# A change to a kernel

A Trainium2 kernel in Tile for eight cores. Each change is traced through the code before it is run; then its result is given, and at the end why.

## The inputs

From the reference program:

~~~python
D_MODEL = 2048
BATCH = 1
SEQ = 256
DEPTH = 1
RET_HEADS = 4
RET_HEAD_DIM = 256
RET_WIDTH = RET_HEADS * RET_HEAD_DIM
RET_CHUNK = 128
RET_ROPE_THETA = 10000.0
MOBA_HEADS = 8
MOBA_HEAD_DIM = 128
MOBA_WIDTH = MOBA_HEADS * MOBA_HEAD_DIM
MOBA_BLOCK = 256
MOBA_TOPK = 3
MOBA_Q_CHUNK = 64
ROPE_THETA = 500000.0
ROT_DIM = MOBA_HEAD_DIM // 4
D_FF = 5632
CONV_WIDTH = 3
EPS = 1e-6
IN_SIZES = (RET_WIDTH, RET_WIDTH, RET_WIDTH, RET_WIDTH,
            MOBA_WIDTH, MOBA_WIDTH, MOBA_WIDTH,
            D_MODEL, D_MODEL)
IN_TOTAL = sum(IN_SIZES)
kernel_name = "hybrid_retention_moba_convffn"
_drawn_inputs = setup_float32
def setup_float32(seed: int = 0) -> dict:
    key = jax.random.key(0)
    ks = jax.random.split(key, 14)
    f32 = jnp.float32
    def normal(k, shape, scale):
        return jax.random.normal(k, shape, f32) * scale
    def gain(k, shape):
        return 1.0 + 0.05 * jax.random.normal(k, shape, f32)
    return {
        "x": jax.random.normal(ks[0], (BATCH, SEQ, D_MODEL), f32),
        "attn_norm_w": gain(ks[1], (DEPTH, D_MODEL)),
        "w_in": normal(ks[2], (DEPTH, D_MODEL, IN_TOTAL), D_MODEL ** -0.5),
        "ret_norm_w": gain(ks[3], (DEPTH, RET_WIDTH)),
        "w_ret_up": normal(ks[4], (DEPTH, RET_WIDTH, D_MODEL), RET_WIDTH ** -0.5),
        "w_moba_up": normal(ks[5], (DEPTH, MOBA_WIDTH, D_MODEL), MOBA_WIDTH ** -0.5),
        "w_out": normal(ks[6], (DEPTH, D_MODEL, D_MODEL), D_MODEL ** -0.5),
        "ffn_norm_w": gain(ks[7], (DEPTH, D_MODEL)),
        "w_ffn_up": normal(ks[8], (DEPTH, D_MODEL, 2 * D_FF), D_MODEL ** -0.5),
        "conv_w": normal(ks[9], (DEPTH, CONV_WIDTH, 2 * D_FF), CONV_WIDTH ** -0.5),
        "conv_b": normal(ks[10], (DEPTH, 2 * D_FF), 0.01),
        "w_ffn_down": normal(ks[11], (DEPTH, D_FF, D_MODEL), D_FF ** -0.5),
        "final_norm_w": gain(ks[12], (D_MODEL,)),
    }
def setup_float32(seed=0):
    import zlib
    import numpy as np
    out = dict(_drawn_inputs(seed))
    spreads = {}
    factors = {'ret_norm_w': 3.491, 'conv_b': 8.0}
    for name, (base, spread) in spreads.items():
        noise = np.random.default_rng([zlib.crc32(name.encode()), seed]).standard_normal(out[name].shape)
        drawn = base * np.exp(spread * noise) if base else spread * noise
        out[name] = __import__('jax').numpy.asarray(drawn.astype(out[name].dtype))
    for name, factor in factors.items():
        out[name] = (out[name] * factor).astype(out[name].dtype)
    return out
def setup_inputs():
    return {k: jnp.asarray(v).astype(jnp.bfloat16) for k, v in setup_float32(0).items()}
~~~

## The kernel

This version passes the check below.

~~~python
import math
from contextlib import ExitStack
import ml_dtypes
import numpy as np
from concourse import bass, mybir
from concourse.libnrt import PhysicalAddress, logical_to_physical_core_id
from concourse.kernels.custom_comms.operand import DstId, remote_transfer
BF = mybir.dt.bfloat16
F32 = mybir.dt.float32
F16 = mybir.dt.float16
ACTF = mybir.ActivationFunctionType
ALU = mybir.AluOpType
AX = mybir.AxisListType
EPS = 1e-6
GROUPS = [list(range(8))]
CORES = ("core_a", "core_b", "hbm")
def input_shard_spec():
    return {
        "w_ret_up": (None, None, CORES),
        "w_moba_up": (None, None, CORES),
        "w_out": (None, None, CORES),
        "w_ffn_down": (None, CORES, None),
        "ret_norm_w": (None, CORES),
        "ffn_norm_w": (None, CORES),
        "final_norm_w": (CORES,),
    }
def _tables():
    pos = np.arange(256, dtype=np.float32)
    f = np.float32(10000.0) ** (-np.arange(0, 256, 2, dtype=np.float32) / np.float32(256))
    ang = (pos[:, None] * f[None, :]).T
    cos, sin = np.cos(ang).astype(np.float32), np.sin(ang).astype(np.float32)
    f2 = np.float32(500000.0) ** (-np.arange(0, 32, 2, dtype=np.float32) / np.float32(32))
    ang2 = (pos[:, None] * f2[None, :]).T
    c2, s2 = np.cos(ang2).astype(np.float32), np.sin(ang2).astype(np.float32)
    rotm = np.concatenate([np.concatenate([c2, c2], 0), np.concatenate([-s2, s2], 0)], 1)
    perm = np.zeros((32, 32), np.float32)
    for m in range(32):
        perm[(m + 16) % 32, m] = 1.0
    i = np.arange(128, dtype=np.float64)
    dec = np.zeros((4, 128, 256), np.float64)
    for h in range(4):
        lg = np.log1p(-np.exp2(-5.0 - h))
        d = i[None, :] - i[:, None]
        diag = np.where(d >= 0, np.exp(lg * np.maximum(d, 0)), 0.0)
        dec[h, :, 0:128] = diag
        dec[h, :, 128:256] = np.exp(lg * (128 + d))
    dec /= 16.0
    tri = np.where(i[None, :] <= i[:, None], 0.0, -1e30)
    return cos, sin, rotm.astype(np.float32), perm, dec.astype(np.float32).reshape(512, 256), tri
def _phys(arm):
    base = arm.logical - arm.logical % 8
    return [logical_to_physical_core_id(base + r, arm.node_id_4 & 1, trn_type="TRN2") for r in range(8)]
def kernel(tc, ins, outs):
    with ExitStack() as es:
        _body(es, tc, ins, outs[0])
def _body(es, tc, ins, out):
    nc = tc.nc
    FR = mybir.dt.float32r
    sb = es.enter_context(tc.sbuf_pool(name="sb", bufs=1))
    big = es.enter_context(tc.sbuf_pool(name="big", bufs=1))
    tmp = es.enter_context(tc.sbuf_pool(name="tmp", bufs=2))
    psp = es.enter_context(tc.psum_pool(name="psp", bufs=8))
    PE, V, S, G, SP = nc.tensor, nc.vector, nc.scalar, nc.gpsimd, nc.sync
    ET = mybir.EngineType
    def T(name, shape, dt=BF):
        return sb.tile(shape, dt, name=name)
    def bank(name, shape, dt=F32):
        return psp.tile(shape, dt, name=name, tag="b")
    def after(inst, target):
        tc.add_manual_dep(inst.ins, target.ins.name, mybir.DependencyInfo(mybir.DependencyClass.Sync, mybir.DependencyReason.DATA))
    cos, sin, rotm, perm, dec, tri = _tables()
    eye = np.eye(128, dtype=np.float32)
    d_idb = nc.inline_tensor(np.concatenate([eye, tri], 1).astype(ml_dtypes.bfloat16), name="c_idb")
    d_rope = nc.inline_tensor((0.25 * np.concatenate([cos, sin], axis=1)).astype(np.float16), name="c_rope")
    d_rotm = nc.inline_tensor(rotm.astype(np.float16), name="c_rotm")
    d_perm = nc.inline_tensor(perm.astype(ml_dtypes.bfloat16), name="c_perm")
    d_dec = nc.inline_tensor((16.0 * dec).astype(np.float16), name="c_dec")
    x = ins["x"][0]
    w_in = ins["w_in"][0].rearrange("(k p) c -> p k c", p=128)
    w_up = ins["w_ffn_up"][0].rearrange("(k p) c -> p k c", p=128)
    Q1 = T("Q1", [128, 2, 256])
    K1 = T("K1", [128, 2, 256])
    VV = T("VV", [128, 2, 2, 128])
    RG = T("RG", [128, 2, 128])
    MQ = T("MQ", [128, 256])
    MK = T("MK", [128, 256])
    ag1r = T("ag1r", [128, 8, 256])
    ag1m = T("ag1m", [128, 8, 256])
    ag2 = [T(f"ag2_{t}", [128, 8, 2, 128]) for t in range(2)]
    ag3 = [T(f"ag3_{t}", [128, 8, 2, 128]) for t in range(2)]
    MV = T("MV", [128, 2, 128])
    agss = T("agss", [128, 8, 2], F32)
    ag5s = [T(f"ag5s_{t}", [128, 8, 3], F32) for t in range(2)]
    shared = [MV, Q1, K1, VV, RG, MQ, MK, ag1r, ag1m, *ag2, *ag3, agss, *ag5s]
    cc = es.enter_context(tc.collective(replica_groups=GROUPS, shared_outs=[t[:] for t in shared], sems=24))
    sems = list(cc.sems)
    es.enter_context(tc.manual_schedule(engines={ET.PE, ET.SP, ET.Activation, ET.DVE, ET.Pool}))
    wz = T("wz", [128, 128])
    V.memset(wz[:], 0.0)
    vt = T("vt", [128, 128])
    cvt = T("cvt", [128, 768])
    V.memset(vt[:], 0.0)
    V.memset(cvt[:], 0.0)
    def warm(n):
        wm = bank("wm", [128, 128])
        for i in range(n):
            PE.matmul(wm[:], wz[:], wz[:], start=True, stop=True)
    warm(26)
    idt = T("idt", [128, 2, 128])
    idb, trib = idt[:, 0, :], idt[:, 1, :]
    xs = big.tile([128, 2, 2048], BF, name="xs", tag="xs")
    def load_x(q, t, h):
        q.dma_start(out=xs[:, t, h * 1024:(h + 1) * 1024], in_=x[t * 128:(t + 1) * 128, h * 1024:(h + 1) * 1024])
    load_x(SP, 0, 0)
    S.dma_start(out=idt[:], in_=d_idb[:, :].rearrange("p (a c) -> p a c", a=2))
    wact = T("wact", [128, 1], F32)
    S.activation(out=wact[:], in_=wz[:, 0:1], func=ACTF.Exp)
    pidv = V.partition_id()
    pidg = G.partition_id()
    WIN = 3
    hist = []
    def load(out_, in_, hold=None, win=WIN):
        d = SP.dma_start(out=out_, in_=in_)
        if win and len(hist) >= win:
            after(d, hist[-win])
        if hold is not None:
            after(d, hold)
        hist.append(d)
        return d
    load_x(S, 1, 0)
    S.dma_start(out=vt[0:16, :], in_=ins["attn_norm_w"][0].rearrange("(k c) -> k c", c=128))
    pid = SP.partition_id()
    par = pid % 2
    wbig = big.tile([128, 3, 16, 256], BF, name="wbig", tag="wbig")
    w1, w2, w3 = wbig[:, 0], wbig[:, 1], wbig[:, 2]
    off = pid * 128 + par * 896
    def load_w(w, o, js=range(4)):
        for j in js:
            ks = slice(4 * j, 4 * j + 4)
            load(w[:, ks, :], w_in[:, ks, bass.ds(o, 256)], win=None)
    load_w(w3, off + 4096, (0, 1))
    load_w(w1, off, (0, 1))
    load_x(SP, 0, 1)
    load_x(SP, 1, 1)
    load_w(w3, off + 4096, (2, 3))
    load_w(w1, off, (2, 3))
    idf = T("idf", [128, 128], FR)
    V.tensor_copy(out=idf[:], in_=idb)
    rotm_t = T("rotm", [32, 2, 256], F16)
    prm = wz
    ropeh = T("ropeh", [128, 2, 256], F16)
    SP.dma_start(out=ropeh[:], in_=d_rope[:, :].rearrange("p (a t) -> p a t", a=2))
    load_w(w2, off + 2048)
    dect = T("dect", [128, 256], F16)
    SP.dma_start(out=dect[:], in_=d_dec[bass.ds((pid // 2) * 128, 128), :])
    wmv = T("wmv", [128, 8, 256])
    xh = w3[:, 0:8, :]
    mvs = w3[:, 8:10, :].rearrange("p h (t c) -> p h t c", t=2)
    small = []
    wgr = T("wgr", [128, 16, 256])
    wgm = T("wgm", [128, 16, 256])
    small.append(lambda: SP.dma_start(out=cvt[8:9, 0:128], in_=ins["ret_norm_w"][:, :]))
    small.append(lambda: SP.dma_start(out=cvt[9:11, 0:128], in_=ins["ffn_norm_w"][0].rearrange("(k c) -> k c", c=128)))
    cw, cb = ins["conv_w"][0], ins["conv_b"]
    ca, cbo = pid * 704, pid * 704 + 5632
    xo = T("xo", [128, 2, 256])
    for s in range(4):
        row = (cw[s:s + 1] if s < 3 else cb)[0].rearrange("(h c) -> h c", h=2)
        small.append(lambda s=s, row=row: SP.dma_start(out=cvt[2 * s:2 * s + 2, 0:704], in_=row[:, bass.ds(ca, 704)]))
    def smalls(n):
        for _ in range(min(n, len(small))):
            small.pop(0)()
    def stream(w, src, n):
        step = w.shape[1] // n
        for j in range(n):
            ks = slice(step * j, step * j + step)
            load(w[:, ks, :], src(ks))
            smalls(1)
    wmu = T("wmu", [128, 8, 256])
    wru = T("wru", [128, 8, 256])
    for j in range(2):
        load(wmv[:, 4 * j:4 * j + 4, :], w_in[:, bass.ds(par * 8 + 4 * j, 4), bass.ds((pid - par) * 128 + 6144, 256)])
    stream(wgr, lambda ks: w_in[:, ks, bass.ds(pid * 256 + 7168, 256)], 4)
    stream(wgm, lambda ks: w_in[:, ks, bass.ds(pid * 256 + 9216, 256)], 4)
    stream(wmu, lambda ks: ins["w_moba_up"][0].rearrange("(k p) c -> p k c", p=128)[:, ks, :], 2)
    stream(wru, lambda ks: ins["w_ret_up"][0].rearrange("(k p) c -> p k c", p=128)[:, ks, :], 2)
    smalls(99)
    onf = T("onf", [128, 128], FR)
    V.memset(onf[:].bitcast(F32), 1.0)
    onb = T("onb", [128, 1])
    V.memset(onb[:], 1.0)
    mhalf = T("mhalf", [128, 2], F32)
    V.memset(mhalf[:], -0.5)
    def bcast(dst, src, pattern="R p f -> S p R f", rearrange=False):
        sem = sems.pop(0)
        kw = {"rearrange" if rearrange else "repeat": pattern}
        inc = cc.remote_dma_broadcast_einops(dst, src, remote_sem=sem, **kw)
        trig = cc.last_trigger
        cc.wait_inc(sem, inc, acquire=[dst])
        return trig
    def pair_send(plan, acquire):
        sem = sems.pop(0)
        for arm in tc.SwitchCoreId([mybir.EngineType.Pool], n=128):
            ph = _phys(arm)
            me = arm.logical % 8
            trs, e = [], 0
            for other, dst, src, n in plan(me % 2):
                pa = PhysicalAddress.from_phys(ph[me ^ 1] if other else ph[me])
                trs.append(remote_transfer(
                    dst_ids=[DstId(rid=arm.pa.rid, pnc=pa.pnc)], dma_engine_mask=((1 << n) - 1) << e,
                    remote_sem=sem.sem, src=src, dst=dst))
                e += n
            cc.remote_dma_fused(trs)
        cc.wait_inc(sem, 16, acquire=acquire)
    def rsqrt(dst, ssum, scale, n):
        v = tmp.tile([128, n], F32, name="rsq_v", tag="rsq_v")
        V.tensor_scalar(out=v[:], in0=ssum, scalar1=scale, scalar2=EPS, op0=ALU.mult, op1=ALU.add)
        G.tensor_tensor(out=dst, in0=v[:], in1=mhalf[:, 0:n], op=ALU.pow)
    def diags(col):
        dgs = []
        for t in range(2):
            dg = tmp.tile([128, 128], FR, name="dg", tag="dg")
            V.tensor_scalar(out=dg[:], in0=idf[:], scalar1=col[:, t:t + 1], scalar2=None, op0=ALU.mult)
            dgs.append(dg)
        return dgs
    def bcast_rows(dgs, name):
        ps = bank(name, [128, 256])
        for t in range(2):
            PE.matmul(ps[:, t * 128:(t + 1) * 128], onf[:], dgs[t][:], start=True, stop=True)
        return ps
    pg = bank("pg", [128, 128])
    gn = T("gn", [128, 16], F32)
    xT = big.tile([128, 16, 256], BF, name="xT", tag="xT")
    ss = T("ss", [128, 2, 2], F32)
    q3p = bank("q3p", [128, 2, 256])
    trs = []
    def transposes(h):
        tr = [bank("tr", [128, 4, 256], BF) for _ in range(2)]
        trs.extend(tr)
        for t in range(2):
            for kk in range(8):
                k = 8 * h + kk
                PE.transpose(tr[kk // 4][:, kk % 4, t * 128:(t + 1) * 128], xs[:, t, k * 128:(k + 1) * 128], idb)
            if h == 0 and t == 0:
                PE.matmul(pg[:, 0:16], vt[:], idt[:, 0, 0:16], start=True, stop=True)
                V.tensor_copy(out=gn[:], in_=pg[:, 0:16])
    def evac(j, n):
        for kk in range(4):
            k = 4 * j + kk
            if kk >= n:
                S.activation(out=xT[:, k, :], in_=trs[j][:, kk, :], func=ACTF.Copy, scale=gn[:, k:k + 1])
            else:
                V.tensor_scalar(out=xT[:, k, :], in0=trs[j][:, kk, :], scalar1=gn[:, k:k + 1], scalar2=None, op0=ALU.mult)
    def squares(h, t):
        junk = tmp.tile([128, 1024], BF, name="junk", tag="junk", bufs=1)
        S.activation(out=junk[:], in_=xs[:, t, h * 1024:(h + 1) * 1024], func=ACTF.Square, accum_out=ss[:, t, h:h + 1])
    def proj_T(ps, w, j):
        for kk in range(4):
            k = 4 * j + kk
            for c in range(2):
                mm = PE.matmul(ps[:, c, :], w[:, k, c * 128:(c + 1) * 128], xT[:, k, :], start=(k == 0 and c == 0), stop=(k == 15 and c == 1))
        return mm
    def proj_N(ps, w, j):
        for kk in range(4):
            k = 4 * j + kk
            for t in range(2):
                PE.matmul(ps[:, t, :], xT[:, k, t * 128:(t + 1) * 128], w[:, k, :], start=(k == 0 and t == 0), stop=(k == 15 and t == 1))
    q1p = bank("q1p", [128, 2, 256])
    transposes(0)
    for t in range(2):
        squares(0, t)
    evac(0, 4)
    evac(1, 4)
    S.dma_start(out=rotm_t[:], in_=d_rotm[:, :].rearrange("p (a t) -> p a t", a=2))
    S.dma_start(out=prm[0:32, 0:32], in_=d_perm[:, :])
    proj_T(q3p, w3, 0)
    proj_T(q3p, w3, 1)
    proj_T(q1p, w1, 0)
    transposes(1)
    for t in range(2):
        squares(1, t)
    evac(2, 4)
    evac(3, 4)
    proj_T(q1p, w1, 1)
    proj_T(q3p, w3, 2)
    proj_T(q3p, w3, 3)
    sst = T("sst", [128, 2], F32)
    V.tensor_reduce(out=sst[:], in_=ss[:], axis=AX.X, op=ALU.add)
    rstd = T("rstd", [128, 2], F32)
    rsqrt(rstd[:], sst[:], 1.0 / 2048, 2)
    dgs = diags(rstd)
    qs = T("qs", [128, 2, 256])
    S.activation(out=qs[:], in_=q3p[:], func=ACTF.Copy)
    proj_T(q1p, w1, 2)
    t3 = [big.tile([32, 2, 256], F32, name=f"t3{a}", tag=f"f2{a}") for a in "ab"]
    for c in range(2):
        V.tensor_tensor(out=t3[0][:, c, :], in0=q3p[0:32, c, :], in1=rotm_t[:, 0, :], op=ALU.mult)
    rsp = bcast_rows(dgs, "rsp")
    rsb = T("rsb", [128, 256], F32)
    S.activation(out=rsb[:], in_=rsp[:], func=ACTF.Copy)
    psw = bank("psw", [128, 2, 256])
    PE.matmul(psw[:], prm[:], qs[:], start=True, stop=True)
    for c in range(2):
        V.tensor_tensor(out=t3[1][:, c, :], in0=psw[0:32, c, :], in1=rotm_t[:, 1, :], op=ALU.mult)
    V.tensor_tensor(out=t3[0][:], in0=t3[0][:], in1=t3[1][:], op=ALU.add)
    qk3 = T("qk3", [128, 2, 256])
    for c in range(2):
        V.tensor_tensor(out=qk3[:, c, :], in0=q3p[:, c, :], in1=rsb[:], op=ALU.mult)
    for c in range(2):
        V.tensor_tensor(out=qk3[0:32, c, :], in0=t3[0][:, c, :], in1=rsb[0:32], op=ALU.mult)
    G.tensor_copy(out=xh, in_=xT[:, bass.ds((pidg % 2) * 8, 8), :])
    def plan3(p):
        d = MQ if p == 0 else MK
        return [(0, d[:], qk3[:, p], 8), (1, d[:], qk3[:, 1 - p], 8)]
    pair_send(plan3, [MQ[:], MK[:]])
    proj_T(q1p, w1, 3)
    rp = big.tile([128, 2, 256], F32, name="rope", tag="rope")
    for a in range(2):
        V.tensor_tensor(out=rp[:, a, :], in0=ropeh[:, a, :], in1=rsb[:], op=ALU.mult)
    qk1 = T("qk1", [128, 2, 256])
    t1 = big.tile([128, 2, 256], F32, name="t1", tag="f2a")
    t2 = big.tile([128, 2, 256], F32, name="t2", tag="f2b")
    for c in range(2):
        V.tensor_tensor(out=t1[:, c, :], in0=q1p[:, c, :], in1=rp[:, 0, :], op=ALU.mult)
        V.tensor_tensor(out=t2[:, c, :], in0=q1p[:, 1 - c, :], in1=rp[:, 1, :], op=ALU.mult)
    V.tensor_tensor(out=qk1[:, 0, :], in0=t1[:, 0, :], in1=t2[:, 0, :], op=ALU.subtract)
    V.tensor_tensor(out=qk1[:, 1, :], in0=t1[:, 1, :], in1=t2[:, 1, :], op=ALU.add)
    V.tensor_copy(out=xo[:], in_=xs[:, :, bass.ds(pidv * 256, 256)])
    def plan1(p):
        d = Q1 if p == 0 else K1
        return [(0, d[:], qk1[:], 8), (1, d[:], qk1[:], 8)]
    pair_send(plan1, [Q1[:], K1[:]])
    ms = bank("ms", [128, 384])
    w2p = bank("w2p", [128, 2, 256])
    for j in range(4):
        proj_N(w2p, w2, j)
    w2s = T("w2s", [128, 2, 2, 128])
    for t in range(2):
        S.activation(out=w2s[:, :, t, :], in_=w2p[:, t, :].rearrange("p (h c) -> p h c", h=2), func=ACTF.Copy, scale=rstd[:, t:t + 1])
    def plan2(p):
        if p == 0:
            return [(0, VV[:], w2s[:], 8), (1, VV[:, 0], w2s[:, 1], 4), (1, VV[:, 1], w2s[:, 0], 4)]
        return [(0, RG[:], w2s[:, 1], 8), (1, RG[:], w2s[:, 0], 8)]
    pair_send(plan2, [VV[:], RG[:]])
    PE.matmul(ms[:, 0:128], MQ[:, 0:128], MK[:, 0:128], start=True, stop=False)
    PE.matmul(ms[:, 128:384], MQ[:, 128:256], MK[:], start=False, stop=False)
    PE.matmul(ms[:, 0:128], idb, trib, start=False, stop=False)
    PE.matmul(ms[:, 256:384], idb, trib, start=False, stop=True)
    mx = T("mx", [128, 2], F32)
    V.reduce_max(out=mx[:, 0:1], in_=ms[:, 0:128], axis=AX.X)
    V.reduce_max(out=mx[:, 1:2], in_=ms[:, 128:384], axis=AX.X)
    sc = 128.0 ** -0.5
    nmx = T("nmx", [128, 2], F32)
    V.tensor_scalar(out=nmx[:], in0=mx[:], scalar1=-sc, scalar2=None, op0=ALU.mult)
    pexp = big.tile([128, 384], F32, name="pexp", tag="f2b")
    sm = T("sm", [128, 2], F32)
    S.activation(out=pexp[:, 0:128], in_=ms[:, 0:128], func=ACTF.Exp, bias=nmx[:, 0:1], scale=sc, accum_out=sm[:, 0:1])
    S.activation(out=pexp[:, 128:384], in_=ms[:, 128:384], func=ACTF.Exp, bias=nmx[:, 1:2], scale=sc, accum_out=sm[:, 1:2])
    rsm = T("rsm", [128, 2], F32)
    V.reciprocal(out=rsm[:], in_=sm[:])
    pb = T("pb", [128, 384])
    V.tensor_scalar(out=pb[:, 0:128], in0=pexp[:, 0:128], scalar1=rsm[:, 0:1], scalar2=None, op0=ALU.mult)
    V.tensor_scalar(out=pb[:, 128:384], in0=pexp[:, 128:384], scalar1=rsm[:, 1:2], scalar2=None, op0=ALU.mult)
    mvp = bank("mvp", [128, 2, 256])
    for k in range(8):
        for t in range(2):
            PE.matmul(mvp[:, t, :], xh[:, k, t * 128:(t + 1) * 128], wmv[:, k, :], start=(k == 0 and t == 0), stop=(k == 7 and t == 1))
    for t in range(2):
        S.activation(out=mvs[:, :, t, :], in_=mvp[:, t, :].rearrange("p (h c) -> p h c", h=2), func=ACTF.Copy, scale=rstd[:, t:t + 1])
    pair_send(lambda p: [(1, MV[:], mvs[:, 1 - p], 16)], [MV[:]])
    mv = w3[:, 10, :].rearrange("p (t c) -> p t c", t=2)
    sp_ = bank("sp_", [128, 384])
    for c in range(2):
        PE.matmul(sp_[:, 0:256], K1[:, c, 0:128], Q1[:, c, :], start=(c == 0), stop=False)
    for c in range(2):
        PE.matmul(sp_[:, 256:384], K1[:, c, 128:256], Q1[:, c, 128:256], start=False, stop=(c == 1))
    sT = T("sT", [128, 384])
    V.tensor_tensor(out=sT[:, 0:256], in0=sp_[:, 0:256], in1=dect[:], op=ALU.mult)
    V.tensor_tensor(out=sT[:, 256:384], in0=sp_[:, 256:384], in1=dect[:, 0:128], op=ALU.mult)
    tg = {}
    def gates():
        for name, wt in (("gr", wgr), ("gm", wgm)):
            gs = T(name + "s", [128, 2, 256])
            th = tg[name] = T(name + "t", [128, 2, 256])
            for c in range(2):
                gp = bank(name + "p", [128, 256])
                for k in range(16):
                    PE.matmul(gp[:], wt[:, k, c * 128:(c + 1) * 128], xT[:, k, :], start=(k == 0), stop=(k == 15))
                    yield
                V.tensor_tensor(out=gs[:, c, :], in0=gp[:], in1=rsb[:], op=ALU.mult)
                S.activation(out=th[:, c, :], in_=gs[:, c, :], func=ACTF.Tanh, scale=0.5)
    gen = gates()
    def fill(n):
        for _ in range(n):
            if next(gen, 1) is not None:
                break
    pT = bank("pT", [128, 384], BF)
    for i in range(3):
        PE.transpose(pT[:, i * 128:(i + 1) * 128], pb[:, i * 128:(i + 1) * 128], idb)
    pTs = T("pTs", [128, 384])
    V.tensor_copy(out=pTs[:], in_=pT[:])
    rth = T("rth", [128, 2, 128])
    S.activation(out=rth[:], in_=RG[:], func=ACTF.Tanh, scale=0.5)
    gsl = T("gsl", [128, 2, 128])
    V.scalar_tensor_tensor(out=gsl[:], in0=rth[:], scalar=1.0, in1=RG[:], op0=ALU.add, op1=ALU.mult)
    fill(5)
    op_ = bank("op_", [128, 2, 256])
    PE.matmul(op_[:, 0, :], sT[:, 0:128], VV[:, :, 0, :], start=True, stop=False)
    PE.matmul(op_[:, 1, :], sT[:, 128:256], VV[:, :, 0, :], start=False, stop=False)
    PE.matmul(op_[:, 1, :], sT[:, 256:384], VV[:, :, 1, :], start=False, stop=True)
    rss = T("rss", [128, 2], F32)
    for t in range(2):
        junk = tmp.tile([128, 1024], BF, name="junk", tag="junk", bufs=1)
        S.activation(out=junk[:, 0:256], in_=op_[:, t, :], func=ACTF.Square, accum_out=rss[:, t:t + 1])
    rr = T("rr", [128, 2], F32)
    rsqrt(rr[:], rss[:], 1.0 / 256, 2)
    og = T("og", [128, 2, 128])
    for t in range(2):
        V.scalar_tensor_tensor(out=og[:, t, :], in0=op_[:, t, 0:128], scalar=rr[:, t:t + 1], in1=gsl[:, t, :], op0=ALU.mult, op1=ALU.mult)
    fill(19)
    pv = bank("pv", [128, 4])
    PE.matmul(pv[:], cvt[:, 0:128], idt[:, 0, 8:12], start=True, stop=True)
    vn = T("vn", [128, 3], F32)
    V.tensor_copy(out=vn[:], in_=pv[:, 0:3])
    rnh = T("rnh", [128, 1], F32)
    V.tensor_scalar(out=rnh[:], in0=vn[:, 0:1], scalar1=0.5, scalar2=None, op0=ALU.mult)
    ogp = bank("ogp", [128, 256], BF)
    for t in range(2):
        PE.transpose(ogp[:, t * 128:(t + 1) * 128], og[:, t, :], idb)
    payr = T("payr", [128, 256])
    pr = V.tensor_scalar(out=payr[:], in0=ogp[:], scalar1=rnh[:], scalar2=None, op0=ALU.mult)
    g1r = bcast(ag1r[:], payr[:])
    V.tensor_tensor(out=w3[:, 10, :], in0=MV[:].rearrange("p t c -> p (t c)"),
                    in1=w3[:, 8:10, :].rearrange("p h x -> p (h x)")[:, bass.ds((pidv % 2) * 256, 256)], op=ALU.add)
    fill(8)
    om = bank("om", [128, 256])
    PE.matmul(om[:, 0:128], mv[:, 0, :], pTs[:, 0:128], start=True, stop=False)
    PE.matmul(om[:, 128:256], mv[:, 0, :], pTs[:, 128:256], start=False, stop=False)
    PE.matmul(om[:, 128:256], mv[:, 1, :], pTs[:, 256:384], start=False, stop=True)
    paym = T("paym", [128, 256])
    pm = S.activation(out=paym[:], in_=om[:], func=ACTF.Copy)
    bcast(ag1m[:], paym[:])
    fill(99)
    wo = T("wo", [128, 16, 256])
    wu = T("wu", [128, 16, 1472])
    for j in range(4):
        ks = slice(4 * j, 4 * j + 4)
        load(wo[:, ks, :], ins["w_out"][0].rearrange("(k p) c -> p k c", p=128)[:, ks, :], hold=(pr, pm)[j > 0])
    wuv = wu[:].rearrange("p (r e) f -> p e r f", e=2)
    w_upv = ins["w_ffn_up"][0].rearrange("(r e p) c -> p e r c", p=128, e=2)
    KS = [2 * r + e for e in range(2) for r in range(8)]
    def load_u(h, c0, c1, holds):
        o = (ca, cbo)[h]
        for j in range(4):
            ks = slice(4 * (j % 2), 4 * (j % 2) + 4)
            load(wuv[:, j // 2, ks, 768 * h + c0:768 * h + c1], w_upv[:, j // 2, ks, bass.ds(o + c0, c1 - c0)], hold=holds[j] if j < len(holds) else None)
    xop = bank("xop", [128, 2, 256], BF)
    for c in range(2):
        for t in range(2):
            PE.transpose(xop[:, c, t * 128:(t + 1) * 128], xo[:, t, c * 128:(c + 1) * 128], idb)
    xoT = T("xoT", [128, 2, 256])
    S.activation(out=xoT[:], in_=xop[:], func=ACTF.Copy)
    xoW = T("xoW", [128, 2, 256])
    hfw = T("hfw", [128, 2], F32)
    V.tensor_scalar(out=hfw[:], in0=vn[:, 1:3], scalar1=0.5, scalar2=None, op0=ALU.mult)
    for c in range(2):
        V.tensor_scalar(out=xoW[:, c, :], in0=xop[:, c, :], scalar1=vn[:, 1 + c:2 + c], scalar2=None, op0=ALU.mult)
    mg = [T(f"mg{t}", [128, 2, 128]) for t in range(2)]
    h2 = []
    def up_mm(ps, w, src, tk, c):
        for k in range(8):
            PE.matmul(ps[:], w[:, k, c * 128:(c + 1) * 128], src[:, k, tk], start=(k == 0), stop=(k == 7))
    def gated(dst, gate, ps, c, tk):
        V.scalar_tensor_tensor(out=dst[:, c, :], in0=gate[:, c, tk], scalar=1.0, in1=ps[:], op0=ALU.add, op1=ALU.mult)
    for t in range(2):
        tk = slice(t * 128, (t + 1) * 128)
        um, ur = [[bank(n, [128, 128]) for _ in range(2)] for n in ("um", "ur")]
        a1, a2 = [tmp.tile([128, 2, 128], F32, name=n, tag=n) for n in ("a1", "a2")]
        for c in range(2):
            up_mm(ur[c], wru, ag1r, tk, c)
            gated(a1, tg["gr"], ur[c], c, tk)
        for c in range(2):
            up_mm(um[c], wmu, ag1m, tk, c)
            gated(a2, tg["gm"], um[c], c, tk)
            h2.append(V.tensor_tensor(out=mg[t][:, c, :], in0=a1[:, c, :], in1=a2[:, c, :], op=ALU.add))
            bcast(ag2[t][:, :, c, :], mg[t][:, c, :])
    x1 = [T(f"x1_{t}", [128, 2, 128], FR) for t in range(2)]
    x1w = [T(f"x1w{t}", [128, 2, 128]) for t in range(2)]
    ssx = T("ssx", [128, 2], F32)
    sxp = bank("sxp", [128, 2])
    h3 = []
    sqs = []
    for t in range(2):
        tk = slice(t * 128, (t + 1) * 128)
        yo = [bank("yo", [128, 128]) for _ in range(2)]
        def out_mm(c, e):
            for r in range(8):
                PE.matmul(yo[c][:], wo[:, 2 * r + e, c * 128:(c + 1) * 128], ag2[t][:, r, e, :], start=(r == 0 and e == 0), stop=(r == 7 and e == 1))
        out_mm(0, 0)
        out_mm(1, 0)
        for c in range(2):
            out_mm(c, 1)
            h3.append(V.scalar_tensor_tensor(out=x1w[t][:, c, :], in0=yo[c][:], scalar=hfw[:, c:c + 1], in1=xoW[:, c, tk], op0=ALU.mult, op1=ALU.add))
            bcast(ag3[t][:, :, c, :], x1w[t][:, c, :])
        for c in range(2):
            V.scalar_tensor_tensor(out=x1[t][:, c, :], in0=yo[c][:], scalar=0.5, in1=xoT[:, c, tk], op0=ALU.mult, op1=ALU.add)
        sq = tmp.tile([128, 2, 128], BF, name="sq", tag="sq")
        S.activation(out=sq[:], in_=x1[t][:], func=ACTF.Square)
        sqs.append(sq)
    s3 = T("s3", [128, 2], F32)
    r3 = T("r3", [128, 2], F32)
    r3b = T("r3b", [128, 256], F32)
    def norm3():
        V.tensor_reduce(out=s3[:], in_=agss[:].rearrange("p r t -> p t r"), axis=AX.X, op=ALU.add)
        rsqrt(r3[:], s3[:], 1.0 / 2048, 2)
        r3p = bcast_rows(diags(r3), "r3p")
        V.tensor_copy(out=r3b[:], in_=r3p[:])
    act = T("act", [128, 6, 256])
    def ffn_mm(lhs, up, t):
        for k in range(16):
            PE.matmul(up[:, t * 128:(t + 1) * 128], lhs(k), ag3[t][:, k // 2, k % 2, :], start=(k == 0), stop=(k == 15))
    post = []
    done = set()
    def finish(i):
        if i >= 0 and i not in done:
            done.add(i)
            post[i][2]()
    def ffn_post(up, idx, kind, k, late):
        u = tmp.tile([128, 258], BF, name="u", tag="u", bufs=3)
        cv = lambda s: vc[:, idx, s:s + 1]
        y = tmp.tile([128, 256], F32, name="y", tag="y", bufs=3)
        V.memset(u[:, 0:2], 0.0)
        if post:
            post[-1][0]()
        if late:
            finish(len(post) - 2)
            post[-1][1]()
            if post[-1][3] == "b":
                finish(len(post) - 1)
        V.tensor_tensor(out=u[:, 2:258], in0=up[:], in1=r3b[:], op=ALU.mult)
        S.activation(out=y[:], in_=u[:, 2:258], func=ACTF.Identity, bias=cv(3), scale=cv(2))
        if post and not late:
            post[-1][1]()
            finish(len(post) - 2)
        st = {}
        def tap1():
            V.scalar_tensor_tensor(out=y[:], in0=u[:, 1:257], scalar=cv(1), in1=y[:], op0=ALU.mult, op1=ALU.add)
        def tap0():
            o = y
            if kind != "a":
                o = st["z"] = tmp.tile([128, 256], BF, name="z", tag="z", bufs=2)
            n = 64 if kind == "t" else 0
            if kind != "b":
                V.scalar_tensor_tensor(out=y[0:n or 128], in0=u[0:n or 128, 0:256], scalar=cv(0)[0:n or 128], in1=y[0:n or 128], op0=ALU.mult, op1=ALU.add)
                th = st["th"] = tmp.tile([128, 256], F32, name="th", tag="th", bufs=2)
                S.activation(out=th[0:n or 128], in_=y[0:n or 128], func=ACTF.Tanh)
            if kind != "a":
                V.scalar_tensor_tensor(out=o[0:128 - n], in0=u[n:128, 0:256], scalar=cv(0)[n:128], in1=y[n:128], op0=ALU.mult, op1=ALU.add)
        def fin_():
            n = 64 if kind == "t" else 128
            if kind != "b":
                g = gs_[k] = tmp.tile([128, 256], BF, name="g", tag="g", bufs=5)
                V.scalar_tensor_tensor(out=g[0:n], in0=st["th"][0:n], scalar=1.0, in1=y[0:n], op0=ALU.add, op1=ALU.mult)
            if kind != "a":
                for p in range(0, 128, n):
                    (G if k < 2 else V).tensor_tensor(out=act[p:p + n, k, :], in0=gs_[k][0:n], in1=st["z"][0:n], op=ALU.mult)
        post.append((tap1, tap0, fin_, kind))
    def flush():
        finish(len(post) - 2)
        post[-1][0]()
        post[-1][1]()
        finish(len(post) - 1)
    def lhs_of(i, h):
        return lambda k: wu[:, k, 768 * h + i * 128:768 * h + (i + 1) * 128]
    gs_ = {}
    first = [bank("up", [128, 256]) for _ in range(4)]
    def row_sums():
        for t in range(2):
            for c in range(2):
                PE.matmul(sxp[:, t:t + 1], sqs[t][:, c, :], onb[:], start=(t == 0 and c == 0), stop=(t == 1 and c == 1))
        hs = V.tensor_copy(out=ssx[:], in_=sxp[:])
        bcast(agss[:], ssx[:])
        return hs
    vc = T("vc", [128, 11, 4], F32)
    def conv_params():
        cvp = bank("cvp", [128, 64])
        for i, c0 in enumerate((0, 128, 256, 384, 512, 640, 576)):
            PE.matmul(cvp[:, 8 * i:8 * i + 8], cvt[:, c0:c0 + 128], idt[:, 0, 0:8], start=(i == 0), stop=(i == 6))
        cvv = cvp[:, 0:56].rearrange("p (i s h) -> p i s h", s=4, h=2)
        for h in range(2):
            half = 0.5 if h == 0 else 1.0
            V.tensor_scalar(out=vc[:, 5 * h:5 * h + 5, :], in0=cvv[:, 0:5, :, h], scalar1=half, scalar2=None, op0=ALU.mult)
            V.tensor_scalar(out=vc[64 * h:64 * h + 64, 10, :], in0=cvv[64 * h:64 * h + 64, 5 + h, :, h], scalar1=half, scalar2=None, op0=ALU.mult)
    def first_mm(h, ts):
        r = None
        for t_ in ts:
            for k0 in range(0, 16, 4):
                for i in range(2):
                    for t in t_:
                        for k in KS[k0:k0 + 4]:
                            PE.matmul(first[2 * h + i][:, t * 128:(t + 1) * 128], lhs_of(i, h)(k), ag3[t][:, k // 2, k % 2, :],
                                      start=(k == 0 and t == 0), stop=(k == 15 and t == 1))
                if h == 0 and t_ == (0,) and k0 == 8:
                    conv_params()
                    r = row_sums()
        return r
    load_u(0, 0, 256, [None, h2[1], h2[3], h3[1]])
    hs = first_mm(0, ((0,), (1,)))
    load_u(1, 0, 256, [hs])
    for h in range(2):
        load_u(h, 256, 704, [])
    wd = big.tile([128, 6, 2048], BF, name="wd", tag="wbig")
    wdn = ins["w_ffn_down"][0]
    for k in range(5):
        load(wd[:, k, :], wdn[k * 128:(k + 1) * 128, :])
    for h in range(2):
        hs_ = slice(64 * h, 64 * h + 64)
        cs_ = slice(1024 * h, 1024 * h + 1024)
        load(wd[hs_, 5, cs_], wdn[640:704, cs_])
    fwb = T("fwb", [128, 256])
    SP.dma_start(out=fwb[:], in_=ins["final_norm_w"][:].partition_broadcast(128))
    norm3()
    G.tensor_copy(out=wu[:, :, 704:768], in_=wu[:, :, 1408:1472])
    for i in range(2):
        ffn_post(first[i], i, "a", i, False)
    first_mm(1, ((0, 1),))
    for i in range(2):
        ffn_post(first[2 + i], 5 + i, "b", i, False)
    def chunked(tiles, h):
        ps = [bank("up", [128, 256]) for _ in tiles]
        for k0 in range(0, 16, 4):
            for j, i in enumerate(tiles):
                for t in range(2):
                    for k in KS[k0:k0 + 4]:
                        PE.matmul(ps[j][:, t * 128:(t + 1) * 128], lhs_of(i, h)(k), ag3[t][:, k // 2, k % 2, :],
                                  start=(k == 0 and t == 0), stop=(k == 15 and t == 1))
        for j, i in enumerate(tiles):
            ffn_post(ps[j], 5 * h + i, "ab"[h], i, False)
    chunked((2, 3, 4), 0)
    chunked((2, 3), 1)
    for kind, i in (("t", 5), ("b", 4)):
        up = bank("up", [128, 256])
        for t in range(2):
            ffn_mm(lhs_of(i, kind == "b"), up, t)
        ffn_post(up, 10 if kind == "t" else 5 + i, kind, i, False)
    flush()
    S.activation(out=wact[:], in_=onb[:], func=ACTF.Sqrt)
    P = (((0, 256),), ((0, 192), (192, 64)))
    sndb = big.tile([128, 2, 2048], BF, name="sndb", tag="xs")
    otb = big.tile([128, 2, 8, 256], BF, name="otb", tag="xT")
    fin = T("fin", [128, 2], F32)
    fs = T("fs", [128, 2, 3], F32)
    V.memset(fs[:], 0.0)
    V.memset(fs[:, :, 2:3], 256 * EPS)
    x2w = big.tile([128, 2, 256], BF, name="x2w", tag="rope")
    wdv = wd[:].rearrange("p k (s f) -> p k s f", s=8)
    def part(buf, o, w):
        return buf[:, 8 * o:8 * o + 8 * w].rearrange("p (s f) -> p s f", s=8)
    rs4 = [[part(ag2[t][:].rearrange("p r c f -> p (r c f)"), o, w) for o, w in P[t]] for t in range(2)]
    ag5 = (ag1r, ag1m)
    grps = {}
    def down_mm(t, u, ks, first=False, last=False, sel=None):
        o, w = P[t][u]
        n = 4 if w < 128 else 2
        if (t, u) not in grps:
            grps[t, u] = [bank("dp", [128, n, w]) for _ in range(8 // n)]
        dps = grps[t, u]
        for i in sel or range(8 // n):
            for k in ks:
                PE.matmul(dps[i][:], act[:, k, t * 128:(t + 1) * 128], wdv[:, k, i * n:(i + 1) * n, o:o + w],
                          start=first and k == ks[0], stop=last and k == ks[-1])
    def down_half(*tus, first=False):
        for t, u in tus:
            o, w = P[t][u]
            n = 4 if w < 128 else 2
            if (t, u) not in grps:
                grps[t, u] = [bank("dp", [128, n, w]) for _ in range(8 // n)]
            for i in range(4 // n):
                for h in range(2):
                    j = i + 4 // n * h
                    rows = slice(64 * h, 64 * h + 64)
                    PE.matmul(grps[t, u][j][:], act[rows, 5, t * 128:(t + 1) * 128], wdv[rows, 5, j * n:(j + 1) * n, o:o + w],
                              start=(t, u) == (1, 1), stop=False)
    def send(t, u):
        o, w = P[t][u]
        n = 4 if w < 128 else 2
        dst = part(sndb[:, t], o, w)
        for i, dp in enumerate(grps[t, u]):
            if i % 2 == 0:
                V.tensor_copy(out=dst[:, i * n:(i + 1) * n], in_=dp[:])
            else:
                S.activation(out=dst[:, i * n:(i + 1) * n], in_=dp[:], func=ACTF.Copy)
        bcast(rs4[t][u], dst, "R p S f -> S p R f", rearrange=True)
    def gather(t, u):
        o, w = P[t][u]
        x2 = bank("x2", [128, w])
        for c in range(2):
            lo, hi = max(o, c * 128), min(o + w, c * 128 + 128)
            if lo < hi:
                PE.matmul(x2[:, lo - o:hi - o], x1[t][:, c, :], idf[:, lo - c * 128:hi - c * 128], start=(lo == o), stop=False)
        for r in range(8):
            PE.matmul(x2[:], idb, rs4[t][u][:, r, :], start=False, stop=(r == 7))
        junk = tmp.tile([128, 1024], BF, name="junk", tag="junk", bufs=1)
        src = x2w[:, t, o:o + w]
        last = o + w == 256
        def square():
            S.activation(out=junk[:, 0:w], in_=x2[:], func=ACTF.Square, accum_out=fs[:, t, u:u + 1])
        if t and last:
            square()
        mul = V.scalar_tensor_tensor(out=src, in0=x2[:], scalar=2048.0 ** 0.5, in1=fwb[:, o:o + w], op0=ALU.mult, op1=ALU.mult)
        if t == 0 or not last:
            if last:
                bcast(ag5[t][:, :, o:o + w], src)
            square()
        if last:
            bcast(ag5s[t][:], fs[:, t, :])
        if t:
            bcast(ag5[t][:, :, o:o + w], src)
        return mul
    def scale(t):
        fsum = T(f"fsum{t}", [128, 1], F32)
        V.tensor_reduce(out=fsum[:], in_=ag5s[t][:].rearrange("p r o -> p (r o)"), axis=AX.X, op=ALU.add)
        frec = T(f"frec{t}", [128, 1], F32)
        V.reciprocal(out=frec[:], in_=fsum[:])
        S.activation(out=fin[:, t:t + 1], in_=frec[:], func=ACTF.Sqrt)
    def store(t, cuts):
        f = fin[:, t:t + 1]
        for lo, mid, hi in cuts:
            if mid < hi:
                S.activation(out=otb[:, t, mid:hi], in_=ag5[t][:, mid:hi], func=ACTF.Copy, scale=f)
            V.tensor_scalar(out=otb[:, t, lo:mid], in0=ag5[t][:, lo:mid], scalar1=f, scalar2=None, op0=ALU.mult)
    def write(t, lo, hi, hold=None):
        d = SP.dma_start(out=out[0, t * 128:(t + 1) * 128, lo * 256:hi * 256], in_=otb[:, t, lo:hi].rearrange("p s f -> p (s f)"))
        if hold is not None:
            after(d, hold)
    A, B, C = (0, 0), (1, 0), (1, 1)
    down_mm(*A, (0, 1, 2), first=True)
    down_mm(*B, (0, 1, 2), first=True, sel=(0, 1))
    down_mm(*A, (3,))
    down_half(A)
    down_mm(*A, (4,), last=True)
    send(*A)
    down_mm(*B, (0, 1, 2), first=True, sel=(2, 3))
    down_mm(*B, (3,))
    down_half(B, C)
    down_mm(*B, (4,), last=True)
    send(*B)
    gather(0, 0)
    down_mm(*C, (0, 1, 2, 3, 4), last=True)
    send(*C)
    gather(1, 0)
    scale(0)
    store(0, ((0, 4, 4),))
    x5 = gather(1, 1)
    write(0, 0, 4, x5)
    store(0, ((4, 6, 8),))
    write(0, 4, 8)
    scale(1)
    store(1, ((0, 2, 2), (2, 6, 8)))
    write(1, 0, 2)
    write(1, 2, 8)
~~~

## The check

Each version is built for the chip and then run in the instruction-level simulator with its race detector on. The run must end, and the outputs must be finite and agree with the reference within bounds. A version can fail by a data race, a semaphore race, a deadlock, NaN or inf, wrong values, a read of memory that it has not written, or a refusal by the build. The simulator fills memory that was never written with NaN and refuses most reads of bytes that still belong to an earlier tile. Tile gives a tile its slot at its first write; tiles of one tag take their slots in the order in which the code first writes them, while other ready work may be reordered; a deadlock over slots is found when the kernel is built.

## Change 1, to the kernel above

~~~diff
--- before.py
+++ after.py
@@ -25,10 +25,11 @@
         "final_norm_w": (CORES,),
     }
 def _tables():
+    f = (np.float32(10000.0) ** (-np.arange(0, 256, 2, dtype=np.float32) / np.float32(256))).astype(np.float64)
+    hi = f[:, None] * 16.0 * np.arange(16)[None, :]
+    lo = f[:, None] * np.arange(16)[None, :]
+    rt = np.concatenate([0.25 * np.cos(hi), 0.25 * np.sin(hi), np.cos(lo), np.sin(lo)], 1).astype(np.float32)
     pos = np.arange(256, dtype=np.float32)
-    f = np.float32(10000.0) ** (-np.arange(0, 256, 2, dtype=np.float32) / np.float32(256))
-    ang = (pos[:, None] * f[None, :]).T
-    cos, sin = np.cos(ang).astype(np.float32), np.sin(ang).astype(np.float32)
     f2 = np.float32(500000.0) ** (-np.arange(0, 32, 2, dtype=np.float32) / np.float32(32))
     ang2 = (pos[:, None] * f2[None, :]).T
     c2, s2 = np.cos(ang2).astype(np.float32), np.sin(ang2).astype(np.float32)
@@ -36,17 +37,8 @@
     perm = np.zeros((32, 32), np.float32)
     for m in range(32):
         perm[(m + 16) % 32, m] = 1.0
-    i = np.arange(128, dtype=np.float64)
-    dec = np.zeros((4, 128, 256), np.float64)
-    for h in range(4):
-        lg = np.log1p(-np.exp2(-5.0 - h))
-        d = i[None, :] - i[:, None]
-        diag = np.where(d >= 0, np.exp(lg * np.maximum(d, 0)), 0.0)
-        dec[h, :, 0:128] = diag
-        dec[h, :, 128:256] = np.exp(lg * (128 + d))
-    dec /= 16.0
-    tri = np.where(i[None, :] <= i[:, None], 0.0, -1e30)
-    return cos, sin, rotm.astype(np.float32), perm, dec.astype(np.float32).reshape(512, 256), tri
+    lg = np.repeat(np.log1p(-np.exp2(-5.0 - np.arange(4))), 128)[:, None].astype(np.float32)
+    return rt, rotm.astype(np.float32), perm, lg
 def _phys(arm):
     base = arm.logical - arm.logical % 8
     return [logical_to_physical_core_id(base + r, arm.node_id_4 & 1, trn_type="TRN2") for r in range(8)]
@@ -68,13 +60,11 @@
         return psp.tile(shape, dt, name=name, tag="b")
     def after(inst, target):
         tc.add_manual_dep(inst.ins, target.ins.name, mybir.DependencyInfo(mybir.DependencyClass.Sync, mybir.DependencyReason.DATA))
-    cos, sin, rotm, perm, dec, tri = _tables()
-    eye = np.eye(128, dtype=np.float32)
-    d_idb = nc.inline_tensor(np.concatenate([eye, tri], 1).astype(ml_dtypes.bfloat16), name="c_idb")
-    d_rope = nc.inline_tensor((0.25 * np.concatenate([cos, sin], axis=1)).astype(np.float16), name="c_rope")
+    rt, rotm, perm, lg = _tables()
+    d_rt = nc.inline_tensor(rt, name="c_rt")
+    d_lg = nc.inline_tensor(lg, name="c_lg")
     d_rotm = nc.inline_tensor(rotm.astype(np.float16), name="c_rotm")
     d_perm = nc.inline_tensor(perm.astype(ml_dtypes.bfloat16), name="c_perm")
-    d_dec = nc.inline_tensor((16.0 * dec).astype(np.float16), name="c_dec")
     x = ins["x"][0]
     w_in = ins["w_in"][0].rearrange("(k p) c -> p k c", p=128)
     w_up = ins["w_ffn_up"][0].rearrange("(k p) c -> p k c", p=128)
@@ -112,11 +102,13 @@
     def load_x(q, t, h):
         q.dma_start(out=xs[:, t, h * 1024:(h + 1) * 1024], in_=x[t * 128:(t + 1) * 128, h * 1024:(h + 1) * 1024])
     load_x(SP, 0, 0)
-    S.dma_start(out=idt[:], in_=d_idb[:, :].rearrange("p (a c) -> p a c", a=2))
+    V.memset(idt[:], 0.0)
+    G.affine_select(out=idb, in_=idb, compare_op=ALU.not_equal, fill=1.0, base=0, pattern=[[-1, 128]], channel_multiplier=1)
     wact = T("wact", [128, 1], F32)
     S.activation(out=wact[:], in_=wz[:, 0:1], func=ACTF.Exp)
     pidv = V.partition_id()
     pidg = G.partition_id()
+    G.affine_select(out=trib, in_=trib, compare_op=ALU.is_ge, fill=-1e30, base=0, pattern=[[-1, 128]], channel_multiplier=1)
     WIN = 3
     hist = []
     def load(out_, in_, hold=None, win=WIN):
@@ -128,6 +120,8 @@
         hist.append(d)
         return d
     load_x(S, 1, 0)
+    rtt = T("rtt", [128, 64], F32)
+    lgt = T("lgt", [128, 1], F32)
     S.dma_start(out=vt[0:16, :], in_=ins["attn_norm_w"][0].rearrange("(k c) -> k c", c=128))
     pid = SP.partition_id()
     par = pid % 2
@@ -148,11 +142,7 @@
     V.tensor_copy(out=idf[:], in_=idb)
     rotm_t = T("rotm", [32, 2, 256], F16)
     prm = wz
-    ropeh = T("ropeh", [128, 2, 256], F16)
-    SP.dma_start(out=ropeh[:], in_=d_rope[:, :].rearrange("p (a t) -> p a t", a=2))
     load_w(w2, off + 2048)
-    dect = T("dect", [128, 256], F16)
-    SP.dma_start(out=dect[:], in_=d_dec[bass.ds((pid // 2) * 128, 128), :])
     wmv = T("wmv", [128, 8, 256])
     xh = w3[:, 0:8, :]
     mvs = w3[:, 8:10, :].rearrange("p h (t c) -> p h t c", t=2)
@@ -228,6 +218,20 @@
         for t in range(2):
             PE.matmul(ps[:, t * 128:(t + 1) * 128], onf[:], dgs[t][:], start=True, stop=True)
         return ps
+    ropeh = T("ropeh", [128, 2, 256], F16)
+    dect = T("dect", [128, 256], F16)
+    S.dma_start(out=rtt[:], in_=d_rt[:, :])
+    SP.dma_start(out=lgt[:], in_=d_lg[bass.ds((pid // 2) * 128, 128), :])
+    hi = [rtt[:, 16 * i:16 * i + 16].unsqueeze(2).broadcast_to([128, 16, 16]) for i in range(2)]
+    lo = [rtt[:, 16 * i:16 * i + 16].unsqueeze(1).broadcast_to([128, 16, 16]) for i in (2, 3)]
+    rm = big.tile([128, 2, 16, 16], F32, name="rm", tag="f2a")
+    for i in range(2):
+        G.tensor_tensor(out=rm[:, 0], in0=hi[i], in1=lo[0], op=ALU.mult)
+        G.tensor_tensor(out=rm[:, 1], in0=hi[1 - i], in1=lo[1], op=ALU.mult)
+        G.tensor_tensor(out=ropeh[:, i, :], in0=rm[:, 0].rearrange("p a b -> p (a b)"), in1=rm[:, 1].rearrange("p a b -> p (a b)"),
+                        op=(ALU.subtract, ALU.add)[i])
+    dist = big.tile([128, 256], mybir.dt.int32, name="dist", tag="f2b")
+    G.iota(dist[:], pattern=[[1, 256]], base=0, channel_multiplier=-1)
     pg = bank("pg", [128, 128])
     gn = T("gn", [128, 16], F32)
     xT = big.tile([128, 16, 256], BF, name="xT", tag="xT")
@@ -273,6 +277,8 @@
     evac(1, 4)
     S.dma_start(out=rotm_t[:], in_=d_rotm[:, :].rearrange("p (a t) -> p a t", a=2))
     S.dma_start(out=prm[0:32, 0:32], in_=d_perm[:, :])
+    S.activation(out=dect[:], in_=dist[:], func=ACTF.Exp, scale=lgt[:])
+    G.affine_select(out=dect[:], in_=dect[:], compare_op=ALU.is_ge, fill=0.0, base=0, pattern=[[1, 256]], channel_multiplier=-1)
     proj_T(q3p, w3, 0)
     proj_T(q3p, w3, 1)
     proj_T(q1p, w1, 0)
~~~

### Trace

1. Hunks in order.
 - `_tables` now returns `rt` [128,64] fp32, `rotm`, `perm` and `lg` [512,1]. The `cos`, `sin`, `dec` and `tri` tables go.
 - `d_idb`, `d_rope` and `d_dec` go; `d_rt` and `d_lg` come.
 - The DMA into `idt` is replaced by `V.memset(idt[:], 0.0)` and two `G.affine_select`, one for `idb` and one for `trib`.
 - New tiles `rtt` [128,64] and `lgt` [128,1], both fp32.
 - The SP DMAs into `ropeh` and `dect` go, and both tiles are created later.
 - New block after `bcast_rows`: two DMAs, `rm` in tag `f2a`, six Pool products and sums, `dist` int32 in tag `f2b`, and an iota.
 - New ScalarE Exp into `dect`, then a Pool select in place.
 - No PSUM bank and no collective semaphore is touched.

2. Are all removed names unused? `pos` stays for `ang2`. `eye`, `tri`, `cos`, `sin` and `dec` fed only the removed inline tensors. `i` in `_tables` served only `dec` and `tri`. The new body names `hi` and `lo` are shadowed by parameters or locals in `gather`, `store` and `write`, and nothing else reads them. No name is left dangling.

3. Identity and mask values. `idb`: the affine value is p − c. Where it is nonzero the zero from memset is kept, and where it is zero the fill 1.0 goes in, giving the identity. `trib`: p − c ≥ 0 keeps 0 and c > p gets −1e30. The old table had `i[None, :] <= i[:, None]` → 0, that is c ≤ p → 0. Row 0: column 0 kept, columns 1..127 masked; row 127: all kept. The two match, and −1e30 is finite in bf16.

4. Can PE read `idt` before it is complete? Its writers are DVE (memset), then Pool twice. The readers `idf`, `PE.transpose(... idb)`, `idt[:, 0, 0:16]` and later `trib` all come after them in the code. These are tile accesses, so Tile draws the read-after-write waits across engines. Each select reads and writes the same partitions, so no Pool core needs another core's bytes.

5. Rope values. Position t = 16a + b. `hi` uses `.unsqueeze(2)`, so a is the outer index; `lo` uses `.unsqueeze(1)`, so b is inner, and the flattening `a b` gives t. Columns 0:16 are 0.25·cos(hi), 16:32 are 0.25·sin(hi), 32:48 cos(lo), 48:64 sin(lo).
 - i=0: 0.25(cos·cos − sin·sin) = 0.25·cos(hi+lo).
 - i=1: `hi[1]·lo[0] + hi[0]·lo[1]` = 0.25·sin(hi+lo).
 - t=0 gives 0.25 and 0; t=255 is a=15, b=15, and 240 + 15 = 255.
 The old angle was rounded in fp32, an error near 1e-5 radians at 255, below fp16 resolution. The values hold.

6. Reuse of `rm` between i=0 and i=1: the second trip overwrites `rm[:, 0]`, which the first `ropeh` sum reads. All are Pool instructions, and each Q7 core works through its own 16 partitions in order, so a core's sum precedes its own overwrite. Tile tracks the write-after-read as well.

7. Decay values. `dist[p, c]` = c − p. For c < 128 the old table was exp(lg·(c−p)) where c ≥ p, otherwise 0. For c ≥ 128 its argument was 128 + (c−128) − p = c − p. The old factors 16 and 1/16 cancel. The new Exp computes exp(lg·(c−p)); the select keeps c − p ≥ 0. Largest masked value: p=127, c=0, head 0: exp(0.03175·127) ≈ 56, finite in fp16, then replaced by 0. Head row: `(pid // 2) * 128` indexes 128 repeats per head, with 512 rows in all; core 7 reads 384..511.

8. Is the Exp operand set legal? `scale` is a [128,1] per-partition fp32 pointer, which the Trainium skill's ScalarE page allows. The input is int32 in SBUF, element-aligned, and the engine computes in fp32; |dist| ≤ 255 converts exactly. Pool touches only SBUF here.

9. Does a wait cycle appear? ScalarE's Exp waits for `dist` (Pool) and `lgt` (SP). Pool's iota stands behind the `rm` products, which wait for `rtt`, issued by ScalarE's own queue before that Exp. SP issues `lgt` after all the streams; those wait on earlier loads through `hist[-win]`, and their destinations `wmv`, `wgr`, `wgm`, `wmu`, `wru` are fresh. `cvt` rows wait for a DVE memset at the head of its queue. So ScalarE stalls for a while, but nothing upstream depends on it. The Pool select waits for that Exp; the next Pool work, the `rsqrt` pow, comes later anyway. No cycle.

10. Slots. Tag `f2a`: `rm`, then `t3[0]`, `t1`. Tag `f2b`: `dist`, then `t3[1]`, `t2`, `pexp`. `t3[0]`'s first DVE write must await Pool's last `rm` read; `t3[1]`'s must await the Exp. Pool's `rm` work and ScalarE's Exp depend on no DVE work that follows `t3`. First writes occur in code order. `rm` is 2048 bytes and `dist` 1024, so neither slot grows.

11. Space, rounding each slot to 32 bytes per partition. `sb` before the change:
 - shared tiles 29952; `wz` through `dect` 5664, to 35616
 - `wmv` through `wru` 29696, to 65312
 - `onf` through `payr`/`paym` 15072, to 80384
 - `wo` and `wu` 55296, to 135680
 - the remainder, `xoT` through `frec`, 11264, to 146944.
 `big`: 24576 + 8192 + 8192 + 3·2048 = 47104, to 194048. `tmp`: 64 + 1024 + 2048 + 2048 + 2048 + 1024 + 1632 + 3072 + 1024 + 2048 + 2560 = 18592, to 212640. New: 256 + 32 = 288, giving 212928. 208 KiB is 212992, so 64 bytes remain. Any hidden constants the builder keeps in SBUF are not visible in the printed lines, and the skill gives the limit only as about 208 KiB.

12. Neighbours: `V.tensor_copy(out=idf[:], in_=idb)` now waits on Pool rather than a DMA, and Pool's first select waits only on the DVE memset ahead of it. `rp` reads `ropeh`, and `sT` reads `dect`, both after Pool's writes and tracked as tiles.

13. Weighing: values, orders, slots and operands all close. The riskiest new access is the `f2b` handover from `dist` to `t3`, closed by the Exp at `in_=dist[:]` being its only read, with nothing behind it that DVE must supply. The one remaining exposure is a build refusal for space, at 64 bytes of slack by this sum. The forecast is a pass.

Verdict before the run: it passes the check (chance of passing: 77 in 100).

### Result

The version was refused by the build.

~~~text
ValueError: Not enough space for pool "tmp" with 18.15625 kb per partition, max_allocated=0 in MemoryType.SB. There was 18.0625 kb per partition left
Pool allocated at kernel.py:65
~~~

## Trying a fix

Step 11 sized `tmp` correctly: 18.15625 kb is 18592 bytes. But the message leaves 18.0625 kb, 18496 bytes, for it, so the build is 96 bytes short where that step saw 64 spare. With its 194336 bytes for `sb` and `big`, the limit comes to 212832, or 160 below its 212992; what takes those is not printed. The change adds `rtt`, 64 fp32 or 256 bytes, and `lgt`, padded to 32, to `sb`; without these 288 bytes 192 would be spare. A repair must free 96 bytes. `rtt` is dead once the Pool products have read it, while `rp`, the first user of the 2048-byte tag `rope`, comes later and already needs `ropeh`, which those products make. Sharing that slot frees 256 bytes and keeps the generated tables.

~~~diff
--- before.py
+++ after.py
@@ -121,5 +121,5 @@
         return d
     load_x(S, 1, 0)
-    rtt = T("rtt", [128, 64], F32)
+    rtt = big.tile([128, 64], F32, name="rtt", tag="rope")
     lgt = T("lgt", [128, 1], F32)
     S.dma_start(out=vt[0:16, :], in_=ins["attn_norm_w"][0].rearrange("(k c) -> k c", c=128))
~~~

`sb` shrinks by 256 bytes and `big` keeps its size, since `rtt` fits in the `rope` slot; 160 bytes should remain after `tmp`. First writes run `rtt`, `rp`, `x2w`, as the code has them. The first write of `rp` now waits for the Pool products, which its read of `ropeh` already implied, so no cycle is added. What remains is a fault in the new Pool selects or the Exp that the space refusal hid. Chance of passing: 88 in 100.

The patched version passed the check.

The pass confirms that freeing 256 bytes from `sb` cures the refusal and that no second fault lay behind it for this check; the patched version was not run on a chip. The forecast's 160 spare bytes fit the pass but are not printed by it. The patch keeps all of the change and adds no order that `rp`'s reads did not already need. The try names only `ropeh` for this, but the first write of `rp` reads `ropeh[:, 0]` alone, which the products of the second trip do not feed. Its read of `rsb` closes that: `rsb` comes from the Pool `pow` in `rsqrt`, which stands behind all the products in Pool's queue. The `xT` slot would also hold `rtt`, but `evac` would then wait for the Pool products.

## Why change 1 failed

The rule that decides the case is that all SBUF pools open at the same time must together fit the space the build has left for them. It comes from the message; the Trainium skill's SBUF page gives only about 208 KiB. Before the change the three pools needed 212640 bytes and fitted, with 192 spare if the same bytes were held back then.

On a chip. The build refuses this version, so no program exists and nothing reaches a chip.

The trace in hindsight. Step 11 added correctly; its subtotals hold, `tmp` included. It failed in its ceiling: "208 KiB is 212992, so 64 bytes remain" treats an approximate figure as exact. The same step says the skill gives the limit "only as about 208 KiB" and that hidden constants are not visible. Step 13 named the refusal for space as the one remaining exposure, yet forecast a pass, and that forecast was false: the place was found and wrongly weighed.

The printed code fixed the direction. The passing version stood at 212640 and the change added 288 bytes with nothing returned, although `rtt` could have used a slot of `big` already paid for, as it does in the patched version. A margin of 64 bytes under an approximate limit did not support a chance of 77 in 100. The exact room could be known only from the message.

To carry over. When a change adds persistent SBUF tiles to a nearly full kernel, a byte total that lands within a few hundred bytes of the approximate 208 KiB does not prove a fit; check whether the new tile could have used a slot already paid for, and weigh a build refusal heavily.
